# A change to a kernel

A Trainium2 kernel in raw Bass. Each change is traced through the code before it is run; then its result is given, and at the end why.

## The inputs

From the reference program:

~~~python
D_MODEL = 1024
BATCH = 1
SEQ = 512
DEPTH = 2
N_MEM = 256
N_MIXERS = 2
N_GLA = (DEPTH + 1) // 2
N_CONV = DEPTH // 2
GLA_HEADS = 4
GLA_DK = 128
GLA_DV = 256
GLA_QK = GLA_HEADS * GLA_DK
GLA_V = GLA_HEADS * GLA_DV
GLA_GATE_RANK = 16
GLA_GATE_NORM = 16.0
GLA_CHUNK = 64
CONV_CH = D_MODEL
CONV_WIDTH = 31
MEM_HEADS = 4
MEM_DH = 128
MEM_W = MEM_HEADS * MEM_DH
D_FF = 2816
ALPHA = (2 * DEPTH) ** 0.25
BETA = (8 * DEPTH) ** -0.25
LN_EPS = 1e-5
RMS_EPS = 1e-6
GLA_IN = 2 * GLA_QK + 2 * GLA_V + GLA_GATE_RANK + MEM_W
GLA_OUT_IN = GLA_V + MEM_W
CONV_IN = 2 * CONV_CH + MEM_W
CONV_OUT_IN = CONV_CH + MEM_W
kernel_name = "hybrid_gla_conformer_deepnorm_memory"
_drawn_inputs = setup_inputs
def setup_inputs(seed: int = 0) -> dict:
    key = jax.random.key(seed)
    ks = jax.random.split(key, 20)
    nrm = lambda k, shape, s: jax.random.normal(k, shape, jnp.float32) * s
    return {
        "x": nrm(ks[0], (BATCH, SEQ, D_MODEL), 1.0),
        "mem": nrm(ks[1], (BATCH, N_MEM, D_MODEL), 1.0),
        "ln_g": 1.0 + nrm(ks[2], (DEPTH, 3, D_MODEL), 0.01),
        "ln_b": nrm(ks[3], (DEPTH, 3, D_MODEL), 0.01),
        "ffn1_w_gu": nrm(ks[4], (DEPTH, D_MODEL, 2 * D_FF), D_MODEL ** -0.5),
        "ffn1_w_down": nrm(ks[5], (DEPTH, D_FF, D_MODEL), BETA * D_FF ** -0.5),
        "ffn2_w_gu": nrm(ks[6], (DEPTH, D_MODEL, 2 * D_FF), D_MODEL ** -0.5),
        "ffn2_w_down": nrm(ks[7], (DEPTH, D_FF, D_MODEL), BETA * D_FF ** -0.5),
        "mem_w_kv": nrm(ks[8], (DEPTH, D_MODEL, 2 * MEM_W), D_MODEL ** -0.5),
        "gla_w_in": nrm(ks[9], (N_GLA, D_MODEL, GLA_IN), D_MODEL ** -0.5),
        "gla_w_gate2": nrm(ks[10], (N_GLA, GLA_GATE_RANK, GLA_QK), GLA_GATE_RANK ** -0.5),
        "gla_b_gate": nrm(ks[11], (N_GLA, GLA_QK), 0.01),
        "gla_g_onorm": 1.0 + nrm(ks[12], (N_GLA, GLA_DV), 0.01),
        "gla_w_out": nrm(ks[13], (N_GLA, GLA_OUT_IN, D_MODEL), BETA * GLA_OUT_IN ** -0.5),
        "conv_w_in": nrm(ks[14], (N_CONV, D_MODEL, CONV_IN), D_MODEL ** -0.5),
        "conv_w_dw": nrm(ks[15], (N_CONV, CONV_WIDTH, CONV_CH), CONV_WIDTH ** -0.5),
        "conv_b_dw": nrm(ks[16], (N_CONV, CONV_CH), 0.01),
        "conv_ln_g": 1.0 + nrm(ks[17], (N_CONV, CONV_CH), 0.01),
        "conv_ln_b": nrm(ks[18], (N_CONV, CONV_CH), 0.01),
        "conv_w_out": nrm(ks[19], (N_CONV, CONV_OUT_IN, D_MODEL), BETA * CONV_OUT_IN ** -0.5),
    }
def setup_inputs(seed=0):
    import zlib
    import numpy as np
    out = dict(_drawn_inputs(seed))
    spreads = {}
    factors = {'gla_w_gate2': 3.108,
     'gla_b_gate': 24.252,
     'gla_g_onorm': 55.629,
     'conv_b_dw': 8.0,
     'conv_ln_g': 53.668,
     'conv_ln_b': 54.165,
     'mem': 3.328,
     'mem_w_kv': 3.24}
    for name, (base, spread) in spreads.items():
        noise = np.random.default_rng([zlib.crc32(name.encode()), seed]).standard_normal(out[name].shape)
        drawn = base * np.exp(spread * noise) if base else spread * noise
        out[name] = __import__('jax').numpy.asarray(drawn.astype(out[name].dtype))
    for name, factor in factors.items():
        out[name] = (out[name] * factor).astype(out[name].dtype)
    return out
~~~

## The kernel

This version passes the check below. Parts that the changes do not touch are left out, as marked.

~~~python
from contextlib import ExitStack
import concourse.bass as bass
from concourse import mybir
ALU = mybir.AluOpType
ACT = mybir.ActivationFunctionType
F32 = mybir.dt.float32
F32R = mybir.dt.float32r
I32 = mybir.dt.int32
AX_X = mybir.AxisListType.X
P = 128
SEQ = 512
D = 1024
DK = D // P
# ... lines 14 to 16 left out
FF = 2816
FK = FF // P
HEADS = 4
# ... lines 20 to 23 left out
WIDTH = 31
PAD = WIDTH - 1
# ... lines 26 to 29 left out
GATE_NORM = 16.0
# ... lines 31 to 44 left out
CONV_N, CONV_OUT_N = 146, 160
DIAG_N = CONV_N + 10
N_CHUNKS = 206
DOWN_K = [4, 4, 7, 7]
# ... lines 49 to 56 left out
TAPS_K = [8, 8, 7, 7]
PE_TAPS = sum(TAPS_K)
PLAIN = 2
# ... lines 60 to 97 left out
def build(nc, a, out):
# ... lines 99 to 101 left out
    with ExitStack() as ctx:
        def sem(name):
            return ctx.enter_context(nc.semaphore(name))
# ... lines 105 to 112 left out
        w_tap_hi = sb("w_tap_hi", [P, 2 * WIDTH], F32R)
        w_tap_lo = sb("w_tap_lo", [P, 2 * WIDTH], F32R)
        tiny = sb("tiny", [P, 72])
        prm = sb("prm", [P, ROWS])
        w_dw = sb("w_dw", [P, DK * WIDTH])
        ident = sb("ident", [P, P])
        ones = sb("ones", [P, P])
# ... lines 120 to 127 left out
        raw = sb("raw", [P, 2, 8, 256])
        whi = sb("whi", [P, 2, 8, 256], F32R)
        wlo = sb("wlo", [P, 2, 8, 256], F32R)
        diag_tmp, = views(("diag_tmp", [P, 8, 2 * P], F32R))
# ... lines 132 to 169 left out
        _, _, b_hi_c, _, b_lo_c = views(("conv_in3", [P, DK, PAD + SEQ], F32), ("align_c3", [P, SEQ - DK * PAD % SEQ], F32),
# ... lines 171 to 194 left out
        T_SUM = [(x11, x12, x11), (x12, x12, x22), (x22, x22, x11), (x21, x21, x22)]
# ... lines 196 to 200 left out
        rows_loaded, first_loaded, consts, gate_w_loaded = (
            sem(n) for n in ("rows_loaded", "first_loaded", "consts", "gate_w_loaded"))
        x_loaded = [sem("x_loaded0"), sem("x_loaded1")]
        mem_loaded = [sem("mem_loaded0"), sem("mem_loaded1")]
        raw_loaded = [sem("raw_loaded0"), sem("raw_loaded1")]
        hi_ready, lo_ready, w_used = sem("hi_ready"), sem("lo_ready"), sem("w_used")
        tr_done, tr_evac = sem("tr_done"), sem("tr_evac")
        mem_hi_ready, mem_ready = sem("mem_hi_ready"), sem("mem_ready")
        kv_evac, kv_stored, kv_loaded, first_hi, first_lo = (
            sem(n) for n in ("kv_evac", "kv_stored", "kv_loaded", "first_hi", "first_lo"))
        silu_done, mul_done, h_hi_done, h_done = (
            sem(n) for n in ("silu_done", "mul_done", "h_hi_done", "h_done"))
        y_even, y_evac, res_done, u0_ready, u_acc, q_acc, sq_done = (
            sem(n) for n in ("y_even", "y_evac", "res_done", "u0_ready", "u_acc", "q_acc", "sq_done"))
        shift_mm, shift_ready, stats_mm, stat_step, var_ready, rs_ready, rstd_diag, mean_mm, rstd_mm = (
            sem(n) for n in ("shift_mm", "shift_ready", "stats_mm", "stat_step", "var_ready",
                             "rs_ready", "rstd_diag", "mean_mm", "rstd_mm"))
        y_half, u_half, sq_half, q_half = (sem(n) for n in ("y_half", "u_half", "sq_half", "q_half"))
        centred, normed, affine_done, x_hi_ready, x_ready = (
            sem(n) for n in ("centred", "normed", "affine_done", "x_hi_ready", "x_ready"))
        gla_evac, z_mm, gate_act, gate_in, gate_chain, exps, prods = (
            sem(n) for n in ("gla_evac", "z_mm", "gate_act", "gate_in", "gate_chain",
                             "exps", "prods"))
        scores_mm, max_done, neg_max_done, p_exp, inv_done, p_norm, pt_mm, pt_evac, mo_mm, mo_hi_done, mo_done = (
            sem(n) for n in ("scores_mm", "max_done", "neg_max_done", "p_exp", "inv_done", "p_norm",
                             "pt_mm", "pt_evac", "mo_mm", "mo_hi_done", "mo_done"))
        kdt_mm, kdt_evac, att_mm, att_evac, ds_mm, state_done, o_mm, o_read, ss_done = (
            sem(n) for n in ("kdt_mm", "kdt_evac", "att_mm", "att_evac", "ds_mm", "state_done",
                             "o_mm", "o_read", "ss_done"))
        reset_done, att_clear, tap_init = sem("reset_done"), sem("att_clear"), sem("tap_init")
        rms_mm, rms_var, rms_rs, rms_diag, rms_bcast, y_scaled, y_ready, y_hi_done, y_done, gla_masks = (
            sem(n) for n in ("rms_mm", "rms_var", "rms_rs", "rms_diag", "rms_bcast", "y_scaled",
                             "y_ready", "y_hi_done", "y_done", "gla_masks"))
        diag_built, diag_stored = sem("diag_built"), sem("diag_stored")
        diag_loaded = [sem("diag_loaded0"), sem("diag_loaded1")]
        early_loaded, early_hi_done, early_done, early_stored = (
            sem(n) for n in ("early_loaded", "early_hi_done", "early_done", "early_stored"))
        conv_lo_loaded = [sem("conv_lo_loaded0"), sem("conv_lo_loaded1")]
        w_sum, ex_hi_ready, ex_lo_ready, part_mm, part_done, t_sum, t_hi_ready, t_ready = (
            sem(n) for n in ("w_sum", "ex_hi_ready", "ex_lo_ready", "part_mm", "part_done", "t_sum", "t_hi_ready", "t_ready"))
        conv_evac, glu_done, taps_done, conv_pad, tap_split, cin_hi_done, cin_done = (
# ... lines 242 to 248 stand in the diff
            def load(n, s, src, free=None):
                if not isinstance(n, int) or n >= 2:
                    if free is None:
                        sp.wait_ge(lo_ready, n - 1)
                    else:
                        sp.wait_ge(hi_ready, free)
                sp.dma_start(raw[:, s, 0:src.shape[1], 0:src.shape[2]], src).then_inc(raw_loaded[s], 16)
            def cols(w, c0, width=256):
                return w[:, :, bass.ds(c0, width)]
            def ffn(f):
# ... lines 259 to 262 left out
                if f == 0:
                    for i in range(FK // 2):
                        load(n0 + 2 * i, 0, cols(w_gu, i * 256))
                        load(n0 + 2 * i + 1, 1, cols(w_gu, i * 256 + FF))
                        if 0 < i <= 2 * len(TAPS_K):
                            sp.wait_ge(diag_built, i)
                            sp.dma_start(diag_dram[(i - 1) // 2, (i - 1) % 2], diag_tmp[:, :, :].bitcast(F32)).then_inc(diag_stored, 16)
                else:
# ... lines 271 to 279 left out
                    if f < 3:
# ... lines 281 to 283 left out
                        sp.wait_ge(x_ready, x_base((LN_GLA_OUT, LN_FFN[1])[f - 1]) + DK)
                        early_load(0)
                        with sp.Fori(3, FK // 2) as i:
# ... lines 287 to 290 left out
                    else:
                        with sp.Fori(0, FK // 2) as i:
                            gate_and_up(i)
                n0 += FK
                def down_loads(p, cs):
                    for c in cs:
                        k, kc = sum(DOWN_K[:c]), DOWN_K[c]
                        load(n0 + 4 * p + c, c % 2, cols(w_dn[:, k:k + kc, :], p * 256))
# ... lines 299 to 303 left out
                with sp.Fori(1, 4) as p:
                    down_loads(p, range(4))
            def diagonals(g):
                kc = TAPS_K[g]
                sp.wait_ge(w_used, DIAG_N + g - 1)
                for half, to in enumerate((whi, wlo)):
                    sp.dma_start(to[:, g % 2, 0:kc, :].bitcast(F32), diag_dram[g, half, :, 0:kc, :]).then_inc(diag_loaded[g % 2], 16)
# ... lines 311 to 333 left out
                sp.dma_start(dw_in[:, :], a["conv_w_dw"][0]).then_inc(rows_loaded, 16)
            mem = a["mem"][0].rearrange("(b p) d -> p b d", p=P)
            w0 = a["mem_w_kv"][0].rearrange("(k p) n -> p k n", p=P)
            for i in range(2):
                half = slice(4 * i, 4 * i + 4)
# ... lines 339 to 345 stand in the diff
                    i = n - 5
                    sp.dma_start(xin[:, :, i * 512:(i + 1) * 512], x_rows[:, :, i * 512:(i + 1) * 512]).then_inc(x_loaded[i], 16)
            load_parameters()
            ffn(0)
# ... lines 350 to 355 left out
            sp.wait_ge(x_ready, x_base(LN_FFN[0]) + DK)
            sp.wait_ge(kv_stored, 64)
            sp.dma_start(kv_of[0], kv_dram[0]).then_inc(kv_loaded, 16)
            with sp.Fori(0, 6) as i:
# ... lines 360 to 366 left out
            def conv_load(j, free=None):
# ... lines 368 to 370 left out
                if free is None:
                    sp.wait_ge(lo_ready, n + j - 1)
                else:
                    sp.wait_ge(hi_ready, free)
                c = CONV_BLOCK[j]
                for g in range(2):
                    sp.dma_start(raw[:, j % 2, :, g * P:(g + 1) * P],
                                 cols(w, g * D + c * P, P)).then_inc(raw_loaded[j % 2], 16)
            for j in range(4):
                conv_load(j)
            sp.wait_ge(x_ready, x_base(LN_FFN[2]) + DK)
# ... lines 382 to 392 left out
            sp.wait_ge(diag_stored, 16 * 2 * len(TAPS_K))
# ... lines 394 to 397 left out
            sp.wait_ge(h_done, 4 * FK)
            sp.wait_ge(res_done, RES_BASE[LN_FFN[3]] + RES_PER * DK)
            for name, tiles in (("ln_g", gain), ("ln_b", offset)):
                for j in range(2):
                    row = a[name][DEPTH - 1, 2, 512 * j:512 * j + 512]
                    sp.dma_start(tiles[j], row.partition_broadcast(P)).then_inc(gain_loaded, 16)
# ... lines 404 to 413 left out
        def _(pool):
            def split_lo(n, s, kc=8, width=256, after_dve=False):
                pool.wait_ge(hi_ready, n + 1)
                if after_dve:
                    pool.wait_ge(lo_ready, n)
                nc.gpsimd.tensor_tensor(wlo[:, s, 0:kc, 0:width], raw[:, s, 0:kc, 0:width],
                                        whi[:, s, 0:kc, 0:width].bitcast(F32), ALU.subtract).then_inc(lo_ready, 1)
            def spare_lo_parts(ln, n0):
                to = a_spare(ln)
                for i in range(2):
                    pool.wait_ge(hi_ready, n0 + 4 + i + 1)
                    pool.wait_ge(lo_ready, n0 + 4 + i)
                    nc.gpsimd.tensor_tensor(to[:, 1, A_K * i:A_K * i + A_K, :], raw[:, i, 0:A_K, :],
                                            to[:, 0, A_K * i:A_K * i + A_K, :].bitcast(F32), ALU.subtract).then_inc(lo_ready, 1)
            def lo_of(base, ks, tok, lo, hi):
                for k in ks:
                    pool.wait_ge(x_hi_ready, base + k + 1)
                    if base:
                        pool.wait_ge(affine_done, base - DK + k + 1)
                    nc.gpsimd.tensor_tensor(lo[:, k, tok], u[:, k, tok], hi[:, k, tok].bitcast(F32),
                                            ALU.subtract).then_inc(x_ready, 1)
# ... lines 435 to 443 left out
            def weight_sums(f, i, s):
                q = summed(f, i, s)
                pool.wait_ge(raw_loaded[s], 16 * (FFN_N[f] // 2 + (3 if f == 3 else 1) + i))
                if not isinstance(q, int) or q >= 2:
                    pool.wait_ge(ex_lo_ready, 2 * q - 2)
                w = raw[:, s, :, :]
# ... lines 450 to 458 left out
            def all_weight_sums(f):
                pool.wait_ge(t_ready, 4 * f + 4)
                with pool.Fori(PLAIN, FK // 2) as i:
                    weight_sums(f, i, 0)
                    weight_sums(f, i, 1)
            nc.gpsimd.memset(ones[:, :], 1.0).then_inc(consts, 1)
            nc.gpsimd.memset(ident[:, :], 0.0).then_inc(consts, 1)
            pool.wait_ge(consts, 2)
            nc.gpsimd.affine_select(out=ident[:, :], in_=ident[:, :], compare_op=ALU.not_equal, fill=1.0,
                                    base=0, pattern=[[-1, P]], channel_multiplier=1).then_inc(consts, 1)
            nc.gpsimd.memset(minus_half, -0.5).then_inc(consts, 1)
            lo_of(0, range(DK), slice(0, SEQ), xlo, xhi)
            pool.wait_ge(tap_split, 1)
# ... lines 472 to 496 stand in the diff
            m = att_mask.rearrange("p (b i) -> p b i", b=TB)
            nc.gpsimd.affine_select(out=m, in_=m, compare_op=ALU.is_ge, fill=0.0, base=0,
                                    pattern=[[0, TB], [1, P]], channel_multiplier=-1).then_inc(gla_masks, 1)
            pool.wait_ge(gla_masks, 2)
            nc.gpsimd.memset(m[0:CHUNK, :, CHUNK:P], 0.0).then_inc(gla_masks, 1)
            for s in range(2):
                pool.wait_ge(hi_ready, GLA_N + 2 + s + 1)
                pool.wait_ge(lo_ready, GLA_N + 2 + s)
                nc.gpsimd.tensor_tensor(whi[:, s, 0:4, RANK:2 * RANK], raw[:, s, 0:4, 0:RANK],
                                        whi[:, s, 0:4, 0:RANK].bitcast(F32), ALU.subtract).then_inc(lo_ready, 1)
            split_lo(GLA_N + 5, 1, after_dve=True)
            with pool.Fori(1, 5) as i:
# ... lines 509 to 520 left out
            all_weight_sums(1)
            norm(LN_FFN[1])
            all_weight_sums(2)
            norm(LN_FFN[2])
            nc.gpsimd.memset(conv_in[:, :, 0:PAD], 0.0).then_inc(conv_pad, 1)
# ... lines 526 to 532 stand in the diff
            split_lo(CONV_OUT_N + 7, 1, B_K, after_dve=True)
            norm(LN_CONV_OUT)
            all_weight_sums(3)
            rsqrt(LN_FFN[3], 0)
            rsqrt(LN_FFN[3], 1)
        @block.scalar
        def _(act):
            def split_hi(turn, s, kc=8, width=256, late=False, used=None):
                n = 2 * turn + s
                if isinstance(n, int) and n >= N_CHUNKS:
                    return
                if not isinstance(n, int) or n >= 2:
                    act.wait_ge(w_used, n - 1 if used is None else used)
                loads = turn + 1 if not isinstance(turn, int) or n < DIAG_N else turn + 3
                if late:
                    loads = turn + 3
                elif isinstance(n, int) and CONV_N <= n < DIAG_N:
                    loads += sum(c is not None for c in CONV_BLOCK[s:n - CONV_N + 1:2])
                act.wait_ge(raw_loaded[s], 16 * loads)
                nc.scalar.copy(whi[:, s, 0:kc, 0:width], raw[:, s, 0:kc, 0:width]).then_inc(hi_ready, 1)
            def extra_hi(f, i, s):
                q = summed(f, i, s)
                act.wait_ge(w_sum, 4 * q + 4)
                nc.scalar.copy(ex_hi[s][:, 2], s4).then_inc(ex_hi_ready, 1)
                nc.scalar.copy(ex_hi[s][:, 0:2], s12[s][:, :, :, :]).then_inc(ex_hi_ready, 1)
            def next_hi(f, i, s):
                last = isinstance(i, int) and i == FK // 2 - 1
                if not isinstance(i, int) or PLAIN <= i + 1 < FK // 2:
                    act.wait_ge(w_sum, 4 * summed(f, i + 1, s) + 4)
                split_hi(FFN_N[f] // 2 + i + 1, s, DOWN_K[s] if last else 8, late=f == 3)
# ... lines 563 to 568 stand in the diff
                act.wait_ge(w_used, FFN_N[f] + 2 * i + 1)
                next_hi(f, i, 0)
                if not isinstance(i, int) or f + i > 0:
                    act.wait_ge(mul_done, gated_by(f, i))
                if by_sums:
                    for n, b in enumerate((0, 3, 2, 1)):
                        tok = slice(n % 2 * HALF, n % 2 * HALF + HALF)
                        nc.scalar.activation(act_out[n // 2][:, tok], bank[b][:, tok], ACT.Silu).then_inc(silu_done, 1)
                else:
                    for t in range(2):
# ... lines 579 to 584 stand in the diff
                act.wait_ge(w_used, FFN_N[f] + 2 * i + 2)
# ... lines 586 to 591 stand in the diff
                    for j, (to, _, _) in enumerate(T_SUM):
                        act.wait_ge(t_sum, 4 * f + j + 1)
                        nc.scalar.copy(t_hi[:, j], to).then_inc(t_hi_ready, 1)
                if f in (1, 2) and (not isinstance(i, int) or 0 < i <= EARLY):
                    act.wait_ge(early_loaded, 16 * (EARLY * (f - 1) + i))
                    nc.scalar.copy(early_hi[:, :, :], early_raw[:, :, :]).then_inc(early_hi_done, 1)
# ... lines 598 to 616 left out
            def shift_copy(ln, b=4):
                act.wait_ge(shift_mm, ln + 1)
                nc.scalar.activation(shift, bank[b][:, :], ACT.Copy, scale=1.0 / P).then_inc(shift_ready, 1)
            def spare_split_hi(f):
                n = FFN_N[f] + FK + 14
                act.wait_ge(res_done, RES_BASE[LN_FFN[f]] + RES_PER * DK)
                act.wait_ge(raw_loaded[0], 16 * (n // 2 + 1 if f < 3 else n // 2 + 3))
                nc.scalar.copy(spare_hi[:, 0:DOWN_K[2], :], raw[:, 0, 0:DOWN_K[2], :]).then_inc(hi_ready, 1)
            def down_pair(f, p):
                t0 = (FFN_N[f] + FK) // 2 + 2 * p
                if p == 3:
                    spare_split_hi(f)
                else:
                    if p == 0:
                        h_hi_parts(f, range(KEPT, 14))
                    split_hi(t0 + 1, 0, DOWN_K[2], late=f == 3)
                    if p == 0:
                        act.wait_ge(mul_done, gated_by(f, FK // 2))
# ... lines 635 to 642 left out
            def out_proj(ln, n0):
                t0 = n0 // 2
                if ln == LN_GLA_OUT:
                    split_hi(t0 + 1, 1, B_K)
                for i in range(2):
                    act.wait_ge(raw_loaded[i], 16 * (t0 + 3 if n0 < DIAG_N else t0 + 5))
                    nc.scalar.copy(a_spare(ln)[:, 0, A_K * i:A_K * i + A_K, :], raw[:, i, 0:A_K, :]).then_inc(hi_ready, 1)
                shift_copy(ln)
                split_hi(t0 + 3, 0, B_K, used=n0 + 3)
                squares(ln, 0)
                split_hi(t0 + 3, 1, B_K, used=n0 + 4)
                squares(ln, 1)
                norm(ln, t0 + 4)
            def affine(ln, h, ks, hi, g_row, b_row, func=ACT.Identity):
                tok, done = tokens(ln, h), DK * (UNIT[ln] + h)
                def rounded(k):
                    act.wait_ge(affine_done, done + k + 1)
                    nc.scalar.copy(hi[:, k, tok], u[:, k, tok]).then_inc(x_hi_ready, 1)
                for k in ks:
                    act.wait_ge(normed, done + k + 1)
                    nc.scalar.activation(u[:, k, tok], u[:, k, tok], func, scale=prm[:, g_row + k:g_row + k + 1],
# ... lines 664 to 668 left out
            def norm(ln, turn, late=False):
                def of(h, *ks):
                    affine(ln, h, ks, xhi, ROW_G + LN_ROW[ln] * DK, ROW_B + LN_ROW[ln] * DK)
                if HALVED[ln] == 4:
                    half_squares(ln, 0, range(4, DK))
                    split_hi(turn, 0, late=late)
# ... lines 675 to 678 left out
                    split_hi(turn, 1, late=late)
                    of(0, 6, 7)
                else:
                    split_hi(turn, 0, late=late, used=2 * turn - 3 if ln in LN_FFN else None)
                    half_squares(ln, 0, range(6, DK))
                    of(0, 0, 1, 2, 3, 4, 5)
                    half_squares(ln, 1, range(6, DK))
                    split_hi(turn, 1, late=late)
                    of(0, 6, 7)
                of(1, *range(DK))
# ... lines 689 to 696 stand in the diff
                if f < 3:
                    norm(LN_FFN[f], (FFN_N[f] + FK) // 2 + 8)
            def exps_of(m, h):
                g = HEADS * m + h
                probs = pp_of[m][:, 0:1024].rearrange("p (b m) -> p b m", b=TB)
# ... lines 702 to 704 left out
                for b in range(TB):
                    nc.scalar.activation(probs[:, b, :], bank[4 + b // 2][:, (b % 2) * 256:(b % 2) * 256 + 256],
                                         ACT.Exp, scale=MEM_SCALE, bias=neg_max[:, b:b + 1],
                                         accum_out=row_sum[:, b:b + 1]).then_inc(p_exp, 1)
            def normalise(m, h):
# ... lines 710 to 712 left out
                for b in range(TB):
                    nc.scalar.activation(probs[:, b, :], probs[:, b, :], ACT.Copy, scale=inv_sum[:, b:b + 1]).then_inc(p_norm, 1)
            def probs_back(m, h):
# ... lines 716 to 718 left out
                if g:
                    act.wait_ge(mo_mm, g)
                nc.scalar.copy(probs_t[:, 0, :], bank[6][:, :]).then_inc(pt_evac, 1)
                if m == 1:
                    act.wait_ge(pt_mm, 2 * g + 2)
                    nc.scalar.copy(probs_t[:, 1, :], bank[7][:, :]).then_inc(pt_evac, 1)
            def mo_hi_copy(m, h):
                g = HEADS * m + h
                act.wait_ge(mo_mm, g + 1)
                nc.scalar.copy(mo_hi_of[m][:, h, :], bank[7][:, :]).then_inc(mo_hi_done, 1)
            def x_part(k0):
                for k in range(k0, k0 + 4):
                    act.wait_ge(tr_done, 1 + DK + k)
                    nc.scalar.copy(u[:, k, :], bank[4 + k % 4][:, :]).then_inc(tr_evac, 1)
                    act.wait_ge(tr_evac, 1 + k)
                    nc.scalar.copy(xhi[:, k, :], u[:, k, :]).then_inc(x_hi_ready, 1)
            for k in range(DK):
                act.wait_ge(tr_done, 1 + k)
                nc.scalar.copy(mem_hi[:, k, :], bank[4 + k % 4][:, 0:NMEM]).then_inc(mem_hi_ready, 1)
                if k == 3:
                    act.wait_ge(first_loaded, 16)
                    for i in (0, 2):
                        nc.scalar.copy(whi[:, 0, i:i + 2, :], raw[:, 0, i:i + 2, :]).then_inc(first_hi, 1)
# ... lines 742 to 748 stand in the diff
                for t in range(2):
                    c = n % 4
                    to = kv_t[:, n // 4, 2 * c + t, :] if c < 2 else kv_v[:, n // 4, t, (c - 2) * 256:(c - 1) * 256]
                    nc.scalar.copy(to, bank[2 * (n % 2) + t][:, 0:NMEM]).then_inc(kv_evac, 1)
                if n in (4, 5):
                    x_part(4 * (n - 4))
                if n == 6:
                    act.wait_ge(tr_done, 2 * DK + 1)
                    nc.scalar.copy(prm[:, :], bank[4][:, 0:ROWS]).then_inc(tr_evac, 1)
                    act.wait_ge(tr_done, 2 * DK + 2)
                    nc.scalar.copy(w_dw[:, :], bank[5][:, 0:DK * WIDTH]).then_inc(tr_evac, 1)
                    act.wait_ge(tr_evac, DK + 2)
                    nc.scalar.copy(w_tap_hi[:, :], w_dw[:, PE_C * WIDTH:(PE_C + 2) * WIDTH]).then_inc(tap_split, 1)
# ... lines 762 to 771 left out
            def step(j, kc=8, width=256):
                act.wait_ge(w_used, GLA_N + j + 1)
                split_hi(t0 + (j + 2) // 2, j % 2, kc, width)
            def gates():
# ... lines 776 to 778 left out
                for h in range(HEADS):
                    act.wait_ge(gate_act, h + 1)
                    nc.scalar.activation(gate_exp[h], gate_exp[h], ACT.Exp, scale=-1.0).then_inc(gate_act, 1)
# ... lines 782 to 784 left out
            def decays(h):
# ... lines 786 to 789 left out
                nc.scalar.activation(exp_a, b_h, ACT.Exp, scale=1.0 / GATE_NORM).then_inc(exps, 1)
                nc.scalar.activation(exp_b, b_h, ACT.Exp, scale=-1.0 / GATE_NORM).then_inc(exps, 1)
                nc.scalar.activation(exp_last[:, h, :], bk[:, h, CHUNK - 1:SEQ:CHUNK], ACT.Exp,
                                     scale=1.0 / GATE_NORM).then_inc(exps, 1)
                act.wait_ge(prods, 4 * h + 2)
                nc.scalar.activation(exp_a, gate_t, ACT.Exp, scale=1.0 / GATE_NORM).then_inc(exps, 1)
            def to_sbuf(dst, b):
                nc.scalar.copy(dst, bank[b][:, :]).then_inc(gla_evac, 1)
# ... lines 798 to 839 left out
            for h in range(HEADS):
# ... lines 841 to 844 left out
                for e, tmp in ((0, exp_a), (1, exp_b)):
                    b = bank[e][:, :]
                    act.wait_ge(o_mm, 2 * h + e + 1)
                    nc.scalar.copy(u[:, 2 * h + e, :], b).then_inc(o_read, 1)
# ... lines 849 to 853 left out
            for k in range(8):
# ... lines 855 to 860 left out
                nc.scalar.copy(y_hi[:, k, :], u[:, k, :]).then_inc(y_hi_done, 1)
# ... lines 862 to 868 left out
            def gated(j):
                n, b = GLU_EVAC.index(2 * (j + 1)), 2 * (j % 2)
                act.wait_ge(w_used, CONV_N + j + 1)
                nc.scalar.copy(conv_in[:, GLU_BLOCK[n], PAD:PAD + SEQ], bank[b][:, :]).then_inc(conv_evac, 1)
# ... lines 873 to 880 left out
            for c in range(2):
                conv_step(4 + c)
                for t in range(2):
                    nc.scalar.copy(qm_c[:, 2 * c + t, :], bank[2 * c + t][:, :]).then_inc(conv_evac, 1)
# ... lines 885 to 888 left out
            act.wait_ge(x_ready, x_base(LN_FFN[2]) + DK)
            for c in range(4, DK):
                nc.scalar.activation(u[:, c, :], shift, ACT.Identity, scale=-1.0,
# ... lines 892 to 899 left out
            for t in range(2):
                act.wait_ge(glu_done, 4 + t + 1)
                nc.scalar.copy(cin_hi[:, t, :], conv_in[:, PE_C + t, :]).then_inc(cin_hi_done, 1)
            normalise(1, 1)
            act.sem_inc(hi_ready, len(TAPS_K))
# ... lines 905 to 916 left out
            split_hi(CONV_OUT_N // 2, 0, A_K)
            probs_back(1, 3)
            mo_hi_copy(1, 3)
            squares(LN_CONV, 2)
# ... lines 921 to 929 stand in the diff
            ln = LN_FFN[3]
            def last_affine(h, *ks):
                affine(ln, h, ks, None, ROW_G + LN_ROW[ln] * DK, ROW_B + LN_ROW[ln] * DK)
            half_squares(ln, 0, range(6, DK))
            last_affine(0, 0, 1, 2, 3, 4)
            half_squares(ln, 1, range(6, DK))
            last_affine(0, 5, 6, 7)
            for i in range(4):
                act.wait_ge(fin_mm, i + 1)
                nc.scalar.copy(out_pairs[:, 2 * i:2 * i + 2, 0:2 * P],
                               bank[FIN_BANK[i]][:, :].rearrange("p (k r) -> p k r", k=2)).then_inc(fin_act, 1)
        @block.vector
        def _(dve):
            def split_lo(n, s, kc=8, width=256):
                dve.wait_ge(hi_ready, n + 1)
                if not isinstance(n, int) or n:
                    dve.wait_ge(lo_ready, n)
                nc.vector.tensor_tensor(wlo[:, s, 0:kc, 0:width], raw[:, s, 0:kc, 0:width],
                                        whi[:, s, 0:kc, 0:width].bitcast(F32), ALU.subtract).then_inc(lo_ready, 1)
            def extra_lo(f, i, s):
                q = summed(f, i, s)
                dve.wait_ge(ex_hi_ready, 2 * q + 1)
                nc.vector.tensor_tensor(ex_lo[s][:, 2], s4, ex_hi[s][:, 2].bitcast(F32), ALU.subtract).then_inc(ex_lo_ready, 1)
# ... lines 953 to 966 stand in the diff
            def x_sums_lo(f):
                for j, (to, _, _) in enumerate(T_SUM):
                    dve.wait_ge(t_hi_ready, 4 * f + j + 1)
                    nc.vector.tensor_tensor(t_lo[:, j], to, t_hi[:, j].bitcast(F32), ALU.subtract).then_inc(t_ready, 1)
            def h_lo_parts(f, ks):
                for k in ks:
                    dve.wait_ge(h_hi_done, FK * f + k + 1)
# ... lines 974 to 983 stand in the diff
                    dve.wait_ge(kv_stored, 64)
                for t in range(2):
                    dve.wait_ge(w_used, FFN_N[f] + 2 * i + 2)
                    dve.wait_ge(silu_done, gated_by(f, i) + t + 1)
                    nc.vector.tensor_tensor(hid[:, 2 * i + t, :], act_out[t], bank[UP_BANKS[i][t]][:, :], ALU.mult).then_inc(mul_done, 1)
                if i + 1 < PLAIN:
                    split_lo(FFN_N[f] + 2 * i + 3, 1)
            def combine(f, i, g, step):
# ... lines 992 to 995 left out
                if step == 0:
                    nc.vector.tensor_scalar(r6, r1, -1.0, None, ALU.mult).then_inc(part_done, 1)
                elif step == 1:
                    nc.vector.tensor_copy(p5_copy[:, :], r5).then_inc(part_done, 1)
                elif step == 2:
                    dve.wait_ge(part_done, 4 * q + 2)
                    nc.vector.scalar_tensor_tensor(out=r3, in0=r6, scalar=-1.0, in1=p5_copy[:, :], op0=ALU.mult,
                                                   op1=ALU.subtract).then_inc(part_done, 1)
                else:
                    nc.vector.tensor_tensor(r5, r6, p5_copy[:, :], ALU.add).then_inc(part_done, 1)
            def summed_pair(f, i):
# ... lines 1007 to 1012 left out
                if f in (1, 2):
                    dve.wait_ge(early_hi_done, EARLY * (f - 1) - 1 + i)
                    dve.wait_ge(early_stored, 16 * (EARLY * (f - 1) - 1 + i))
                    nc.vector.tensor_tensor(early_lo[:, :, :], early_raw[:, :, :], early_hi[:, :, :].bitcast(F32),
                                            ALU.subtract).then_inc(early_done, 1)
# ... lines 1018 to 1028 left out
                for m, b in enumerate((4, 7, 6, 5)):
                    tok = slice(m % 2 * HALF, m % 2 * HALF + HALF)
                    dve.wait_ge(silu_done, gated_by(f, i) + m + 1)
                    nc.vector.tensor_tensor(hid[:, bass.ds(2 * i + m // 2, 1), tok],
                                            act_out[m // 2][:, tok].rearrange("p (a s) -> p a s", a=1),
                                            bank[b][:, tok].rearrange("p (a s) -> p a s", a=1), ALU.mult).then_inc(mul_done, 1)
# ... lines 1035 to 1051 left out
            def take_shift(ln):
                dve.wait_ge(y_evac, Y_BASE[ln] + 1)
                dve.wait_ge(shift_ready, ln + 1)
                nc.vector.tensor_tensor(u[:, 0, :], u[:, 0, :], shift, ALU.subtract).then_inc(u0_ready, 1)
# ... lines 1056 to 1212 left out
            def norm(ln, h):
# ... lines 1214 to 1219 left out
                def scale(k):
# ... lines 1221 to 1227 left out
                nc.vector.tensor_tensor(
                    diag_rstd[:, tok].rearrange("p (b c) -> p b c", b=n),
                    ident[:, :].rearrange("p (a c) -> p a c", a=1).to_broadcast([P, n, P]),
                    rs[:, part].rearrange("p (b a) -> p b a", a=1).to_broadcast([P, n, P]), ALU.mult).then_inc(rstd_diag, 1)
# ... lines 1232 to 1242 left out
            def ffn(f):
                for i in range(PLAIN):
                    plain_pair(f, i)
                dve.wait_ge(mul_done, gated_by(f, PLAIN))
# ... lines 1247 to 1250 left out
            def maxima(m, h):
# ... lines 1252 to 1258 left out
                nc.vector.tensor_scalar(neg_max, row_max, -MEM_SCALE, None, ALU.mult).then_inc(neg_max_done, 1)
# ... lines 1260 to 1265 left out
            def normalise(m, h):
# ... lines 1267 to 1270 left out
                for b in range(TB):
                    nc.vector.tensor_scalar(probs[:, b, :], probs[:, b, :], inv_sum[:, b:b + 1], None,
                                            ALU.mult).then_inc(p_norm, 1)
            def probs_back(m, h):
# ... lines 1275 to 1277 left out
                if g:
                    dve.wait_ge(mo_mm, g)
                nc.vector.tensor_copy(probs_t[:, 1, :], bank[7][:, :]).then_inc(pt_evac, 1)
            def mo_lo_part(m, h):
                dve.wait_ge(mo_hi_done, HEADS * m + h + 1)
                nc.vector.tensor_tensor(mo_lo_of[m][:, h, :], bank[7][:, :], mo_hi_of[m][:, h, :].bitcast(F32),
                                        ALU.subtract).then_inc(mo_done, 1)
            def mem_low(ks):
                for k in ks:
                    dve.wait_ge(mem_hi_ready, k + 1)
                    nc.vector.tensor_tensor(mem_lo[:, k, :], bank[4 + k % 4][:, 0:NMEM], mem_hi[:, k, :].bitcast(F32),
                                            ALU.subtract).then_inc(mem_ready, 1)
            mem_low(range(4))
            for i in (0, 2):
                dve.wait_ge(first_hi, i // 2 + 1)
                nc.vector.tensor_tensor(wlo[:, 0, i:i + 2, :], raw[:, 0, i:i + 2, :], whi[:, 0, i:i + 2, :].bitcast(F32),
                                        ALU.subtract).then_inc(first_lo, 1)
            mem_low(range(4, 6))
            dve.wait_ge(hi_ready, 1)
# ... lines 1297 to 1303 stand in the diff
            nc.vector.memset(reset, 1.0).then_inc(reset_done, 1)
            dve.wait_ge(reset_done, 1)
            nc.vector.memset(reset[:, 0:SEQ:CHUNK], 0.0).then_inc(gate_chain, 1)
            def gates():
                for h in range(HEADS):
# ... lines 1309 to 1311 left out
                for h in range(HEADS):
                    dve.wait_ge(gate_in, h + 1)
                    dve.wait_ge(gate_act, 2 * HEADS + h + 1)
                    nc.vector.scalar_tensor_tensor(out=gate_exp[h], in0=bk[:, h, :], scalar=0.0, in1=gate_exp[h],
                                                   op0=ALU.min, op1=ALU.subtract).then_inc(gate_chain, 1)
                    dve.wait_ge(gate_chain, 2 * h + 2)
                    nc.vector.tensor_tensor_scan(bk[:, h, :], reset, gate_exp[h], 0.0, ALU.mult, ALU.add).then_inc(gate_chain, 1)
                dve.wait_ge(gate_chain, 2 * HEADS + 1)
            def decayed(h):
# ... lines 1321 to 1326 left out
                nc.vector.tensor_tensor(gate_t.rearrange("p (c s) -> p c s", s=CHUNK),
                                        b_h[:, :, CHUNK - 1:CHUNK].to_broadcast([P, NCH, CHUNK]), b_h,
                                        ALU.subtract).then_inc(prods, 1)
                dve.wait_ge(exps, 4 * h + 1)
                nc.vector.scalar_tensor_tensor(out=qkv[:, h, :], in0=qkv[:, h, :], scalar=GLA_SCALE, in1=exp_a,
                                               op0=ALU.mult, op1=ALU.mult).then_inc(prods, 1)
                dve.wait_ge(exps, 4 * h + 2)
                nc.vector.tensor_tensor(ke[:, h, :], qkv[:, 4 + h, :], exp_b, ALU.mult).then_inc(prods, 1)
                dve.wait_ge(exps, 4 * h + 4)
                nc.vector.tensor_tensor(qkv[:, 4 + h, :], qkv[:, 4 + h, :], exp_a, ALU.mult).then_inc(prods, 1)
# ... lines 1337 to 1513 left out
        def _(pe):
# ... lines 1515 to 1578 left out
            def fed_half(ln, h, s, banks):
                tok, base = tokens(ln, h), x_base(ln, h)
# ... lines 1581 to 1789 left out
            def outputs(m, h):
# ... lines 1791 to 1797 left out
                last.then_inc(mo_mm, 1)
            def keep_busy(count):
                for _ in range(count):
                    nc.tensor.matmul(bank[0][:, 0:P], ones[:, :], ones[:, :], start=True, stop=True)
# ... lines 1802 to 1804 left out
            for k in range(DK):
# ... lines 1806 to 1811 left out
                for b in range(MB):
                    last = nc.tensor.transpose(bank[4 + k % 4][:, b * P:(b + 1) * P], mem_in[:, b, k * P:(k + 1) * P], ident[:, :])
                last.then_inc(tr_done, 1)
            def x_part(k0):
                pe.wait_ge(x_loaded[k0 // 4], 16)
                for k in range(k0, k0 + 4):
# ... lines 1818 to 1821 left out
                    for b in range(TB):
                        last = nc.tensor.transpose(bank[4 + k % 4][:, b * P:(b + 1) * P], xin[:, b, k * P:(k + 1) * P], ident[:, :])
                    last.then_inc(tr_done, 1)
            def parameters():
                pe.wait_ge(rows_loaded, 16 * 8)
                pe.wait_ge(tr_evac, 5)
                nc.tensor.transpose(bank[4][:, 0:ROWS], rows_in[:, :], ident[0:ROWS, 0:ROWS]).then_inc(tr_done, 1)
                pe.wait_ge(tr_evac, 6)
                for k in range(DK):
                    last = nc.tensor.transpose(bank[5][:, k * WIDTH:(k + 1) * WIDTH], dw_in[:, k * P:(k + 1) * P],
                                               ident[0:WIDTH, 0:WIDTH])
# ... lines 1833 to 1841 stand in the diff
                        if n == 0:
                            pe.wait_ge(mem_ready, k + 1)
                            if k < 4 and k % 2 == 0:
# ... lines 1845 to 1850 stand in the diff
                    for j in range(MB):
                        to, rows = bank[2 * (n % 2) + j][:, 0:256], slice(j * P, (j + 1) * P)
                        for k in range(DK):
                            nc.tensor.matmul(to, mem_hi[:, k, rows], whi[:, n % 2, k, :], start=(k == 0), stop=False)
                            nc.tensor.matmul(to, mem_hi[:, k, rows], wlo[:, n % 2, k, :], start=False, stop=False)
                            last = nc.tensor.matmul(to, mem_lo[:, k, rows], whi[:, n % 2, k, :], start=False, stop=(k == DK - 1))
# ... lines 1857 to 1868 left out
            def qkv_chunk(j):
# ... lines 1870 to 1872 left out
                else:
                    values(j)
            def values(j):
                pe.wait_ge(lo_ready, n0 + 4 + j + 1)
                for b in range(TB):
                    to = bank[2 * (j % 2) + b // 2][:, (b % 2) * 256:(b % 2) * 256 + 256]
                    tok = slice(b * P, (b + 1) * P)
                    for k in range(DK):
                        nc.tensor.matmul(to, xhi[:, k, tok], whi[:, j % 2, k, :], start=(k == 0), stop=False, skip_group_check=True)
                        nc.tensor.matmul(to, xhi[:, k, tok], wlo[:, j % 2, k, :], start=False, stop=False, skip_group_check=True)
                        last = nc.tensor.matmul(to, xlo[:, k, tok], whi[:, j % 2, k, :], start=False, stop=(k == DK - 1),
                                                skip_group_check=True)
                last.then_inc(w_used, 1)
            def gates_of_r(first, count):
                for i in range(first, first + count):
                    j, k = divmod(i, DK)
                    if k == 0:
                        pe.wait_ge(lo_ready, n0 + 12 + j + 1)
# ... lines 1891 to 1898 left out
            def low_rank():
                for s in range(2):
                    pe.wait_ge(lo_ready, n0 + 2 + s + 1)
# ... lines 1902 to 2118 left out
~~~

## The check

Each version is built for the chip and then run in the instruction-level simulator with its race detector on. The run must end, and the outputs must be finite and agree with the reference within bounds. A version can fail by a data race, a semaphore race, a deadlock, NaN or inf, wrong values, a read of memory that it has not written, or a refusal by the build. The simulator fills memory that was never written with NaN and refuses most reads of bytes that still belong to an earlier tile.

## Change 1, to the kernel above

~~~diff
--- before.py
+++ after.py
@@ -242,7 +242,9 @@
             sem(n) for n in ("conv_evac", "glu_done", "taps_done", "conv_pad", "tap_split",
                              "cin_hi_done", "cin_done"))
         fin_mm, fin_act, fin_dve, out_stored = (sem(n) for n in ("fin_mm", "fin_act", "fin_dve", "out_stored"))
-        gain_loaded, fin_rows, rows_centred = (sem(n) for n in ("gain_loaded", "fin_rows", "rows_centred"))
+        gain_loaded, fin_rows, rows_centred, b_hi_done = (
+            sem(n) for n in ("gain_loaded", "fin_rows", "rows_centred", "b_hi_done"))
+        second_loaded, second_hi, second_lo = (sem(n) for n in ("second_loaded", "second_hi", "second_lo"))
         block = ctx.enter_context(nc.Block())
         @block.sync
         def _(sp):
@@ -339,7 +341,9 @@
                 sp.dma_start(mem_in[:, :, i * 512:(i + 1) * 512], mem[:, :, i * 512:(i + 1) * 512]).then_inc(mem_loaded[i], 16)
                 sp.dma_start(raw[:, 0, half, :], w0[:, half, 0:256]).then_inc(raw_loaded[0] if i else first_loaded, 16)
             x_rows = a["x"][0].rearrange("(b p) d -> p b d", p=P)
-            for n in range(1, 8):
+            sp.dma_start(raw[:, 1, 0:4, :], w0[:, 0:4, 256:512]).then_inc(second_loaded, 16)
+            sp.dma_start(raw[:, 1, 4:8, :], w0[:, 4:8, 256:512]).then_inc(raw_loaded[1], 16)
+            for n in range(2, 8):
                 w = a["mem_w_kv"][n // 4].rearrange("(k p) n -> p k n", p=P)
                 load(KV_N + n, n % 2, cols(w, n % 4 * 256))
                 if n in (5, 6):
@@ -472,25 +476,10 @@
             nc.gpsimd.tensor_tensor(w_tap_lo[:, :], w_dw[:, PE_C * WIDTH:(PE_C + 2) * WIDTH], w_tap_hi[:, :].bitcast(F32),
                                     ALU.subtract).then_inc(tap_split, 1)
             pool.wait_ge(tap_split, 2)
-            def diagonal(i):
-                g, kc = i // 2, TAPS_K[i // 2]
-                if i:
-                    pool.wait_ge(diag_stored, 16 * i)
-                values = (w_tap_lo if i % 2 else w_tap_hi)[:, :].bitcast(F32).rearrange("p (t j) -> p j t", t=2)
-                for t in range(2):
-                    last = nc.gpsimd.tensor_tensor(
-                        diag_tmp[:, 0:kc, t * P:(t + 1) * P],
-                        ident[:, :].rearrange("p (a c) -> p a c", a=1).to_broadcast([P, kc, P]),
-                        values[:, sum(TAPS_K[:g]):sum(TAPS_K[:g]) + kc, t:t + 1].to_broadcast([P, kc, P]), ALU.mult)
-                last.then_inc(diag_built, 1)
-            for i in range(PLAIN):
-                diagonal(i)
             pool.wait_ge(t_ready, 4)
             for i in range(PLAIN, FK // 2):
                 weight_sums(0, i, 0)
                 weight_sums(0, i, 1)
-                if i < 2 * len(TAPS_K):
-                    diagonal(i)
             norm(LN_FFN[0])
             nc.gpsimd.memset(att_mask, 1.0).then_inc(gla_masks, 1)
             pool.wait_ge(gla_masks, 1)
@@ -526,7 +515,10 @@
             rsqrt(LN_CONV, 0)
             pool.wait_ge(rstd_diag, UNIT[LN_CONV] + 1)
             split_lo(CONV_OUT_N + 2, 0, B_K, after_dve=True)
-            pool.wait_ge(hi_ready, CONV_OUT_N + 4)
+            pool.wait_ge(raw_loaded[1], 16 * (CONV_OUT_N // 2 + 4))
+            pool.wait_ge(mo_mm, 2 * HEADS)
+            nc.gpsimd.tensor_copy(b_hi_c[:, :, :], raw[:, 1, :, :]).then_inc(b_hi_done, 1)
+            pool.wait_ge(b_hi_done, 1)
             pool.wait_ge(w_used, DIAG_N + len(TAPS_K))
             nc.gpsimd.tensor_tensor(b_lo_c[:, :, :], raw[:, 1, :, :], b_hi_c[:, :, :].bitcast(F32), ALU.subtract).then_inc(lo_ready, 1)
             spare_lo_parts(LN_CONV_OUT, CONV_OUT_N)
@@ -563,6 +555,18 @@
             def h_hi_parts(f, ks):
                 for k in ks:
                     nc.scalar.copy(h_hi[:, k, :], hid[:, k, :]).then_inc(h_hi_done, 1)
+            def diagonal(i, t):
+                g, kc = i // 2, TAPS_K[i // 2]
+                if i == 0 and t == 0:
+                    act.wait_ge(tap_split, 2)
+                elif t == 0:
+                    act.wait_ge(diag_stored, 16 * i)
+                for j in range(kc):
+                    c = t * WIDTH + sum(TAPS_K[:g]) + j
+                    last = nc.scalar.activation(diag_tmp[:, j, t * P:(t + 1) * P], ident[:, :], ACT.Copy,
+                                                scale=(w_tap_lo if i % 2 else w_tap_hi)[:, c:c + 1].bitcast(F32))
+                if t:
+                    last.then_inc(diag_built, 1)
             def ffn_pair(f, i):
                 by_sums = not isinstance(i, int) or i >= PLAIN
                 sums_next = not isinstance(i, int) or PLAIN <= i + 1 < FK // 2
@@ -579,6 +583,8 @@
                         nc.scalar.activation(act_out[t], bank[t][:, :], ACT.Silu).then_inc(silu_done, 1)
                 if sums_next:
                     extra_hi(f, i + 1, 0)
+                if f == 0 and i < 2 * len(TAPS_K):
+                    diagonal(i, 0)
                 if isinstance(i, int) and i == FK // 2 - 1:
                     act.wait_ge(mul_done, gated_by(f, i))
                     h_hi_parts(f, range(KEPT))
@@ -586,6 +592,8 @@
                 next_hi(f, i, 1)
                 if sums_next:
                     extra_hi(f, i + 1, 1)
+                if f == 0 and i < 2 * len(TAPS_K):
+                    diagonal(i, 1)
                 if isinstance(i, int) and i == 0:
                     if f == 0:
                         act.wait_ge(kv_stored, 64)
@@ -689,8 +697,12 @@
             def ffn(f):
                 for i in range(PLAIN):
                     ffn_pair(f, i)
-                with act.Fori(PLAIN, FK // 2 - 1) as i:
-                    ffn_pair(f, i)
+                if f == 0:
+                    for i in range(PLAIN, FK // 2 - 1):
+                        ffn_pair(f, i)
+                else:
+                    with act.Fori(PLAIN, FK // 2 - 1) as i:
+                        ffn_pair(f, i)
                 ffn_pair(f, FK // 2 - 1)
                 for p in range(4):
                     down_pair(f, p)
@@ -742,7 +754,10 @@
                 if k == 5:
                     act.wait_ge(raw_loaded[0], 16)
                     nc.scalar.copy(whi[:, 0, 4:8, :], raw[:, 0, 4:8, :]).then_inc(hi_ready, 1)
-            split_hi(0, 1)
+            act.wait_ge(second_loaded, 16)
+            nc.scalar.copy(whi[:, 1, 0:4, :], raw[:, 1, 0:4, :]).then_inc(second_hi, 1)
+            act.wait_ge(raw_loaded[1], 16)
+            nc.scalar.copy(whi[:, 1, 4:8, :], raw[:, 1, 4:8, :]).then_inc(hi_ready, 1)
             for n in range(8):
                 act.wait_ge(w_used, n + 1)
                 split_hi(n // 2 + 1, n % 2)
@@ -921,9 +936,8 @@
             split_hi(CONV_OUT_N // 2, 1, A_K)
             squares(LN_CONV, 3)
             split_hi(CONV_OUT_N // 2 + 1, 0, B_K)
-            act.wait_ge(raw_loaded[1], 16 * (CONV_OUT_N // 2 + 4))
-            act.wait_ge(mo_mm, 2 * HEADS)
-            nc.scalar.copy(b_hi_c[:, :, :], raw[:, 1, :, :]).then_inc(hi_ready, 1)
+            act.sem_inc(hi_ready, 1)
+            nc.scalar.activation(tiny[:, 68:69], ones[:, 0:1], ACT.Silu)
             affine(LN_CONV, 0, range(DK), c_hi, ROW_CG, ROW_CB, ACT.Silu)
             out_proj(LN_CONV_OUT, CONV_OUT_N)
             ffn(3)
@@ -953,14 +967,11 @@
                 dve.wait_ge(ex_hi_ready, 2 * q + 2)
                 nc.vector.tensor_tensor(ex_lo[s][:, 0:2], s12[s][:, :, :, :], ex_hi[s][:, 0:2].bitcast(F32),
                                         ALU.subtract).then_inc(ex_lo_ready, 1)
-            def x_sums(f):
+            def x_sums(f, js):
                 base = x_base((None, LN_GLA_OUT, LN_FFN[1], LN_CONV_OUT)[f]) if f else 0
-                for j, (to, plus, minus) in enumerate(T_SUM):
-                    if f:
-                        dve.wait_ge(x_hi_ready, base + (DK if j else DK // 2))
-                        dve.wait_ge(x_ready, base + (0, DK // 2, DK, DK)[j])
-                    else:
-                        dve.wait_ge(x_ready, DK)
+                dve.wait_ge(x_ready, base + DK)
+                for j in js:
+                    to, plus, minus = T_SUM[j]
                     if j:
                         dve.wait_ge(t_sum, 4 * f + j)
                     nc.vector.tensor_tensor(to, plus, minus, ALU.subtract).then_inc(t_sum, 1)
@@ -974,10 +985,12 @@
                     nc.vector.tensor_tensor(h_lo[:, k, :], hid[:, k, :], h_hi[:, k, :].bitcast(F32), ALU.subtract).then_inc(h_done, 1)
             def plain_pair(f, i):
                 if i == 0:
-                    x_sums(f)
+                    x_sums(f, (0, 1))
                 else:
                     x_sums_lo(f)
                 split_lo(FFN_N[f] + 2 * i + 2, 0)
+                if i == 0:
+                    x_sums(f, (2, 3))
                 if i + 1 == PLAIN:
                     extra_lo(f, i + 1, 0)
                 if f + i == 0:
@@ -1297,7 +1310,13 @@
             nc.vector.tensor_tensor(wlo[:, 0, 4:8, :], raw[:, 0, 4:8, :], whi[:, 0, 4:8, :].bitcast(F32),
                                     ALU.subtract).then_inc(lo_ready, 1)
             mem_low(range(6, 8))
-            for n in range(1, 10):
+            dve.wait_ge(second_hi, 1)
+            nc.vector.tensor_tensor(wlo[:, 1, 0:4, :], raw[:, 1, 0:4, :], whi[:, 1, 0:4, :].bitcast(F32),
+                                    ALU.subtract).then_inc(second_lo, 1)
+            dve.wait_ge(hi_ready, 2)
+            nc.vector.tensor_tensor(wlo[:, 1, 4:8, :], raw[:, 1, 4:8, :], whi[:, 1, 4:8, :].bitcast(F32),
+                                    ALU.subtract).then_inc(lo_ready, 1)
+            for n in range(2, 10):
                 split_lo(n, n % 2)
             ffn(0)
             dve.wait_ge(x_ready, x_base(LN_FFN[0]) + DK)
@@ -1833,9 +1852,8 @@
                 last.then_inc(tr_done, 1)
             keep_busy(2)
             for n in range(8):
-                if n:
+                if n >= 2:
                     pe.wait_ge(lo_ready, n + 1)
-                if n >= 2:
                     pe.wait_ge(kv_evac, 2 * (n - 1))
                 if n % 4 < 2:
                     for k in range(DK):
@@ -1845,6 +1863,10 @@
                                 pe.wait_ge(first_lo, k // 2 + 1)
                             elif k == 4:
                                 pe.wait_ge(lo_ready, 1)
+                        elif n == 1 and k == 0:
+                            pe.wait_ge(second_lo, 1)
+                        elif n == 1 and k == 4:
+                            pe.wait_ge(lo_ready, 2)
                         for t in range(2):
                             last = mm3(bank[2 * (n % 2) + t][:, 0:NMEM], n % 2, k, t, mem_hi[:, k, :], mem_lo[:, k, :], k == 0, k == DK - 1)
                 else:
~~~

### Trace

1. Hunks in order.
- Semaphores: adds `b_hi_done`, `second_loaded`, `second_hi`, `second_lo`.
- Sync: chunk 1 into `raw[:, 1]` becomes two DMAs, rows 0:4 on `second_loaded`, rows 4:8 on `raw_loaded[1]`; the loop starts at 2.
- Pool: `diagonal` and its calls are removed, with the waits on `diag_stored`.
- Pool: the copy `raw[:, 1]` to `b_hi_c` moves here, with waits on `raw_loaded[1]`, `mo_mm`, `b_hi_done`; `wait_ge(hi_ready, CONV_OUT_N + 4)` is removed.
- Scalar: new `diagonal(i, t)` writes `diag_tmp` from `ident` with scale columns of `w_tap_hi`/`w_tap_lo`; called twice in `ffn_pair` for f == 0; that loop is unrolled.
- Scalar: `split_hi(0, 1)` becomes two half copies into `whi[:, 1]`.
- Scalar: the `b_hi_c` copy becomes `act.sem_inc(hi_ready, 1)` and a Silu into `tiny[:, 68:69]`.
- Vector: `x_sums` takes `js` and waits for `x_ready >= base + DK`; j = 2, 3 move after `split_lo`.
- Vector: `wlo[:, 1]` is written in two halves.
- Tensor: waits for n = 1 become `second_lo >= 1` (k = 0) and `lo_ready >= 2` (k = 4).

2. Chunk 1. Do counts survive the split? `raw_loaded[1]` still gets one 16, `hi_ready` one increment (second half, value 2), `lo_ready` one (value 2). Rows 0:4: `second_loaded` 16, copy, `second_hi` 1, subtract, `second_lo` 1, matmuls k = 0..3. Rows 4:8: `raw_loaded[1]` 16, `hi_ready` 2, `lo_ready` 2, matmuls k = 4..7. The load of chunk 3 waits `lo_ready >= 2`, given by the later vector instruction, which started after `hi_ready >= 2` and follows the rows 0:4 subtract on the vector queue, a strict FIFO. Slot 0 is loaded in the same two-part form. The dropped `dve.wait_ge(lo_ready, 1)` guarded different slots of `wlo`; value 1 comes from an earlier vector instruction. This part closes.

3. Diagonal values. Old: `values[p, j, t]` is column `t * WIDTH + sum + j`; new `c = t * WIDTH + sum(TAPS_K[:g]) + j`. For i = 7, t = 1, j = 6: 31 + 23 + 6 = 60, below 62. The values agree. The scale is a `[128, 1]` fp32 pointer; the Trainium skill, "ScalarE: Activation LUTs", allows scale as a per-partition pointer. The output is float32r from the scalar engine, as with `whi`. The first read waits `tap_split >= 2`, after both tap tiles are written.

4. Diagonal cycle. Does it deadlock? Sync, trip i, issues loads n0+2i and n0+2i+1, then waits `diag_built >= i` and stores. With 8 chunks first, n0 = 8. `diag_built` reaches i at the end of scalar `ffn_pair(0, i-1)`, which splits chunks 2i+8 and 2i+9, both issued before that wait. `diagonal(i, 0)` waits `diag_stored >= 16*i`, given by the store of trip i, which needs only `diagonal(i-1, 1)`. Trip 1: `diagonal(0, 0)` needs `tap_split` 2, which pool gives after `lo_of(0, ...)`. Trip 8: store 8 needs `diagonal(7, 1)`, the last built. `next_hi(0, i, 1)` needs loads of trip i+1, issued after store i. No cycle appears. Only one store is in flight at a time, so `diag_stored` counts cleanly, and the overwrite of `diag_tmp` follows the store's completion. Which tensors alias `diag_tmp` is in lines left out.

5. `x_sums`. The single wait `x_ready >= base + DK` is at least as strong as each old wait, since `lo_of` increments `x_ready` after `x_hi_ready`. j = 2 waits `t_sum >= 4f + 2`, j = 3 waits 4f + 3. Scalar copies `t_hi` at the end of `ffn_pair(f, 0)` after `t_sum`; the `split_lo` now placed before j = 2 needs chunk n0+2, split earlier in that pair. The order resolves.

6. The moved `b_hi_c` copy, constants. `CONV_OUT_N = 160`. The scalar engine's `split_hi(81, 0)` handles chunk 162 and brings `hi_ready` to 163. Chunk 163 sits in `raw[:, 1]`; old wait `raw_loaded[1] >= 16 * 84 = 1344`, matching `loads = turn + 3` for turn 81. Pool waits 1344 and `mo_mm >= 8`, copies, waits `b_hi_done >= 1`, subtracts, and brings `lo_ready` to 164. The pool-to-pool dependency has its semaphore. A float32r output on pool already exists in `wlo`, and a cast in `tensor_copy` is a plain SBUF operation. Any earlier user of the bytes behind `b_hi_c` other than `mo_mm` is in lines left out.

7. Is `raw[:, 1]` protected? The next load into slot 1 is chunk 165, which by `load` waits `lo_ready >= 164`, given by the `b_lo_c` subtract after the copy. The calls for these chunks are left out; if one passes `free`, it would wait on `hi_ready` only, which no longer covers the copy, but in the old code the subtract also read `raw[:, 1]`, so `lo_ready` was needed. This closes.

8. The count 164 on `hi_ready`. The queue now holds `nc.scalar.copy(whi[:, 0, ...]).then_inc(hi_ready, 1)` from `split_hi(81, 0)` and directly after it `act.sem_inc(hi_ready, 1)`, with no wait between. The Trainium skill, "PSUM — Partial Sum Buffer", states that semaphore operations are sequencer instructions, and that the sequencer waits only until earlier instructions are dispatched, not complete. So from 162 the bare increment can fire while the copy of chunk 162 is in flight, and `hi_ready` reads 163.

9. Who waits for 163? Pool: `split_lo(CONV_OUT_N + 2, 0, B_K, after_dve=True)` runs `pool.wait_ge(hi_ready, 163)` and then reads `whi[:, 0, 0:kc]`. Two increments can meet that wait: the copy's completion or the bare increment. In the old code value 164 was attached to an engine instruction behind the copy. Can anything else order the pool read after the copy? Its other waits are `rstd_diag` and `lo_ready >= 162`, which concern the norm and chunk 161. Neither depends on chunk 162.

10. A counter-check. The passing code has `act.sem_inc(hi_ready, len(TAPS_K))` after `normalise(1, 1)`. There the last instruction that increments `hi_ready` lies several instructions back, with waits in between (`glu_done` and the lines of `normalise`), so it may well be ordered through those waits; the lines that decide are left out. It does not close the new case, where the two increments are adjacent and a waiter sits on the value between them.

11. The Silu into `tiny[:, 68:69]` reads `ones`, written at the start and ordered by many later waits; 69 is within 72. Whether column 68 is used elsewhere is in lines left out.

12. Weighing. The chunk 1 split, the diagonals and `x_sums` close on printed lines. The open fault is the unordered pair of increments on `hi_ready` around the wait for 163. It is present in every schedule as a missing order, and it comes before the possible read of `whi[:, 0]` during its write, which would show as a data race. The detector may treat the bare increment as ordered behind the copy, in which case the version passes. The forecast is a semaphore race.

Verdict before the run: it fails with a semaphore race (chance of passing: 40 in 100).

### Result

The version failed with a semaphore race.

~~~text
SemaphoreRace: Pool (I-1231) waits for semaphore $110 hi_ready >= 163, which can be met by Activation (I-3121) (incremented it to 163) and also by Activation (I-3122) (incremented it to 164): on hardware the wait may pass after either.
~~~

## Trying a fix

Steps 8 and 9 found this fault: I-3121 is the copy of chunk 162, which completes `hi_ready` at 163, and I-3122 is the bare `act.sem_inc(hi_ready, 1)`, giving 164. Pool's I-1231 waits for 163. The 164th increment must be ordered after that copy; carried by the Silu behind it, it is.

~~~diff
--- before.py
+++ after.py
@@ -937,6 +937,5 @@
             squares(LN_CONV, 3)
             split_hi(CONV_OUT_N // 2 + 1, 0, B_K)
-            act.sem_inc(hi_ready, 1)
-            nc.scalar.activation(tiny[:, 68:69], ones[:, 0:1], ACT.Silu)
+            nc.scalar.activation(tiny[:, 68:69], ones[:, 0:1], ACT.Silu).then_inc(hi_ready, 1)
             affine(LN_CONV, 0, range(DK), c_hi, ROW_CG, ROW_CB, ACT.Silu)
             out_proj(LN_CONV_OUT, CONV_OUT_N)
~~~

The Silu is an engine instruction behind the chunk 162 copy in the scalar queue, so its increment completes later, as the old `b_hi_c` copy's did. The count still passes 164, and `spare_lo_parts` still meets 165 and 166. Pool's copy into `b_hi_c` follows the wait for 163. What remains open is hidden: other uses of `tiny` column 68 and of the bytes behind `b_hi_c` and `diag_tmp`, likely sound but in lines left out. Chance of passing: 77 in 100.

The patched version passed the check.

The run confirms that the patched version passes the whole check; it was not run on a chip. The patch cures the fault: the increment now rides on an engine instruction behind the copy. The sentence before the run that the 164th increment must be ordered after that copy is too strict: an increment ordered after Pool's wait for 163 would be safe too. The patch keeps the moved copy and the Silu, and gives up only that the increment can go out ahead of the Silu. Another place would be a wait for `hi_ready` at 163 before the bare increment, which no run tested. Column 68 of `tiny` and the aliases stay unprinted, so the forecast guessed there.

## Why change 1 failed

The deciding rule comes from the Trainium skill, "PSUM — Partial Sum Buffer": an increment attached to an engine instruction fires on its completion, while a semaphore operation on the sequencer waits only for dispatch. Before the change, the 164th increment was attached to the `b_hi_c` copy, behind the `whi` copy on the same FIFO queue.

A chip would be exposed too: by the same rule pool could read `whi[:, 0]` while it is being written and produce a wrong `wlo` (not run).

The trace in hindsight. Steps 8 and 9 decided it, and both hold. The result settles the doubt of step 12: the detector does not order the bare increment behind the copy. Several steps rested on left-out lines: n0 = 8 in step 4, the aliases in steps 4 and 6, the use of column 68 in step 11, the load calls in step 7, the waits around `act.sem_inc(hi_ready, len(TAPS_K))` in step 10. So step 12 is wrong that the diagonals close on printed lines: step 4 itself leaves the aliases of `diag_tmp` open. That earlier increment stands in the patched version, which passed; what protects it is not printed.

To carry over. When an increment attached to an engine instruction is replaced by a bare `sem_inc` to keep a count, list the waits on lower values that it could help to meet, and check that the bare increment is ordered after each such wait, or after the completion of the increments that the wait counts; otherwise add such a wait on the issuing engine, or attach the increment to an engine instruction behind the earlier ones on the same in-order queue.
